# A change to a kernel

A Trainium2 kernel in raw Bass. Each change is traced through the code before it is run; then its result is given, and at the end why.

## The inputs

From the reference program:

~~~python
D_MODEL = 1024
BATCH = 1
SEQ = 2048
DEPTH = 1
HEAD_DIM = 64
ATTN_GROUPS = ((128, 1), (512, 4), (2048, 16))
N_ATTN_GROUPS = len(ATTN_GROUPS)
HEADS_PER_GROUP = 8
N_ATTN_HEADS = N_ATTN_GROUPS * HEADS_PER_GROUP
ATTN_OUT_WIDTH = HEADS_PER_GROUP * HEAD_DIM
QKV_WIDTH = 3 * N_ATTN_HEADS * HEAD_DIM
BLOCK = 128
REL_BUCKETS = 32
REL_MAX_DIST = 2048
SSM_WIDTH = D_MODEL // 2
SSM_GROUP = 16
SSM_GROUPS = SSM_WIDTH // SSM_GROUP
SSM_STATE = 64
IN_WIDTH = QKV_WIDTH + SSM_WIDTH + 2 * D_MODEL
N_EXPERTS = 32
TOP_K = 4
D_FF = D_MODEL
SWIGLU_LIMIT = 7.0
SWIGLU_ALPHA = 1.702
EPS = 1e-6
kernel_name = "hybrid_dilated_attn_s5_moe_block"
~~~

The reference program's inputs, by name, type and shape:

~~~text
x: float32 [1, 2048, 1024]
g_mix: float32 [1, 1024]
w_in: float32 [1, 1024, 7168]
q_gain: float32 [1, 3, 64]
k_gain: float32 [1, 3, 64]
rel_bias: float32 [32, 24]
ssm_a_re: float32 [1, 32, 64]
ssm_a_im: float32 [1, 32, 64]
ssm_log_dt: float32 [1, 32]
ssm_b_re: float32 [1, 32, 64, 16]
ssm_b_im: float32 [1, 32, 64, 16]
ssm_c_re: float32 [1, 32, 16, 64]
ssm_c_im: float32 [1, 32, 16, 64]
ssm_d: float32 [1, 512]
w_glu: float32 [1, 512, 512]
b_glu: float32 [1, 512]
w_attn_proj: float32 [1, 512, 1024]
w_ssm_proj: float32 [1, 512, 1024]
w_out: float32 [1, 1024, 1024]
g_ffn: float32 [1, 1024]
w_router: float32 [1, 1024, 32]
b_router: float32 [1, 32]
w_gate_up: float32 [1, 32, 1024, 2048]
b_gate_up: float32 [1, 32, 2048]
w_down: float32 [1, 32, 1024, 1024]
b_down: float32 [1, 32, 1024]
~~~

## The kernel

This version passes the check below. Parts that the changes do not touch are left out, as marked.

~~~python
from contextlib import ExitStack
import numpy as np
import concourse.bass as bass
from concourse import mybir
ALU = mybir.AluOpType
ACT = mybir.ActivationFunctionType
AX = mybir.AxisListType
F32 = mybir.dt.float32
F32R = mybir.dt.float32r
I32 = mybir.dt.int32
U32 = mybir.dt.uint32
ds = bass.ds
P = 128
D = 1024
KD = D // P
S = 2048
NT = S // P
DH = 64
GROUPS = ((128, 1), (512, 4), (2048, 16))
HG = 8
AW = HG * DH
NFT = AW // P
# ... lines 23 to 52 left out
    def sb(self, name, shape, dt=F32):
        return self.ctx.enter_context(self.nc.sbuf_tensor(f"{self.tag}_{name}", list(shape), dt))
# ... lines 55 to 84 left out
        t_ = Tools(nc, ctx, "cst")
# ... lines 86 to 101 left out
def project(nc, x, g_row, w_in, ident, u_d, qkv_d, gate_d):
# ... lines 103 to 110 left out
    with ExitStack() as ctx:
        t_ = Tools(nc, ctx, "prj")
# ... lines 113 to 132 left out
        before = [sum(k == Q for k in kinds[:n]) for n in range(len(kinds) + 1)]
# ... lines 134 to 138 left out
        with nc.Block() as block:
# ... lines 140 to 230 left out
            def _(act):
# ... lines 232 to 244 left out
                def high(b):
                    for h in range(2):
                        act.wait_ge(turned, 2 * b + h + 1)
                        act.activation(hh[:, 4 * h:4 * h + 4, b * P:(b + 1) * P],
                                       pt[h][:, :].rearrange("p (k n) -> p k n", k=4), ACT.Copy).then_inc(hh_ready, 1)
                def split(s):
# ... lines 251 to 257 left out
                    act.activation(wh[:, s % RING, :], raw[s % RAW][:, :], ACT.Copy).then_inc(wh_ready, 1)
                def leave(n):
# ... lines 260 to 268 left out
                    else:
# ... lines 270 to 273 left out
                        act.activation(ot[n % OR][:, :], po[n % OB][:, :],
                                       ACT.Sigmoid if kind == GATE else ACT.Copy).then_inc(o_ready, 1)
# ... lines 276 to 355 left out
def s5(nc, u_d, ident, prm, y_out):
# ... lines 357 to 366 left out
    with ExitStack() as ctx:
        t_ = Tools(nc, ctx, "s5")
# ... lines 369 to 396 left out
        with nc.Block() as block:
# ... lines 398 to 422 left out
            def _(pool):
# ... lines 424 to 430 left out
                def build(p, z, free):
# ... lines 432 to 444 left out
                    for (a, b, c, d), dst, off, n, op in (
# ... lines 446 to 450 left out
                        pool.tensor_tensor(dst[z][:, 0, off:off + n * SC], tmp[0][:, 0:n * SC], tmp[1][:, 0:n * SC], op[0])
                        last = pool.tensor_tensor(dst[z][:, 1, off:off + n * SC], tmp[2][:, 0:n * SC],
# ... lines 453 to 525 left out
            def _(act):
# ... lines 527 to 530 left out
                def save_inputs(p, z):
                    act.wait_ge(t8, p + 1)
                    act.activation(u8[z][:, :], ps_8[:, :], ACT.Copy).then_inc(acts, 1)
                    act.wait_ge(tin, p + 1)
                    act.activation(inT[z][:, :, :], ps_in[:, 0:2 * P].rearrange("p (r n) -> p r n", r=2),
                                   ACT.Copy).then_inc(acts, 1)
# ... lines 537 to 648 left out
                    dve.wait_ge(scanned, p + 1)
                with dve.Fori(0, PAIRS // 2) as i:
                    for z in range(2):
                        scan(2 * i + z, z)
                for n in range(HC * TS):
                    k, j = divmod(n, TS)
                    dve.wait_ge(yt_ready, n + 1)
                    first = k * P * TS + j
                    dve.tensor_copy(yT[:, :, first:first + (P - 1) * TS + 1:TS],
                                    ps_u[n % 2][:, :].rearrange("p (f n) -> p f n", f=SW // P)).then_inc(yt_saved, 1)
def bucket_onehot():
    hot = np.zeros((BUCKETS + 1, len(GROUPS), STEPS_W), np.float32)
    exact = BUCKETS // 2
    for g, (window, dilation) in enumerate(GROUPS):
        steps = 2 * P - 1 - np.arange(STEPS_W)
        inside = (steps >= 0) & (steps <= window // dilation)
        dist = np.clip(steps, 0, None) * dilation
        far = exact + (np.log(np.maximum(dist, 1).astype(np.float32) / exact) / np.log(MAX_DIST / exact)
                       * (BUCKETS - exact)).astype(np.int32)
        bucket = np.where(dist < exact, dist, np.minimum(far, BUCKETS - 1))
        hot[bucket[inside], g, np.nonzero(inside)[0]] = 1.0
        hot[BUCKETS, g] = np.where(inside, 0.0, MASKED)
    return hot
def bias_tables(nc, rel_bias, onehot, rows_d, bias, jflip):
    NG, NH = len(GROUPS), len(GROUPS) * HG
    with ExitStack() as ctx:
        t_ = Tools(nc, ctx, "bia")
        rel = t_.sb("rel", [BUCKETS + 1, NH])
        hot = t_.sb("hot", [BUCKETS + 1, NG, STEPS_W])
        rows = t_.sb("rows", [HG, NG, STEPS_W])
        hank = t_.sb("hank", [P, NH, 2 * P])
        pr = [t_.ps(f"pr{g}") for g in range(NG)]
        pf = [t_.ps(f"pf{n}") for n in range(4)]
        loaded, negated, rows_ready, rows_saved, rows_out, hank_in, flipped, saved = t_.sems(
            "loaded negated rows_ready rows_saved rows_out hank_in flipped saved")
        with nc.Block() as block:
            @block.sync
            def _(sp):
                sp.dma_start(rel[0:BUCKETS, :], rel_bias).then_inc(loaded, 16)
                sp.dma_start(hot[:, :, :], onehot).then_inc(loaded, 16)
                sp.wait_ge(rows_saved, NG)
                sp.dma_start(rows_d.rearrange("(g h) s -> h g s", g=NG), rows[:, :, :]).then_inc(rows_out, 16)
                sp.wait_ge(rows_out, 16)
                shifted = bass.AP(rows_d.tensor, rows_d.offset, [[1, P], [STEPS_W, NH], [1, 2 * P]])
                sp.dma_start(hank[:, :, :], shifted).then_inc(hank_in, 16)
            @block.vector
            def _(dve):
                dve.memset(rel[BUCKETS:BUCKETS + 1, :], 1.0)
                dve.wait_ge(loaded, 32)
                dve.tensor_scalar(rel[0:BUCKETS, :], rel[0:BUCKETS, :], -1.0, None, ALU.mult).then_inc(negated, 1)
                for g in range(NG):
                    dve.wait_ge(rows_ready, g + 1)
                    dve.tensor_copy(rows[:, g, :], pr[g][0:HG, 0:STEPS_W]).then_inc(rows_saved, 1)
                for n in range(NH // 2):
                    dve.wait_ge(flipped, n + 1)
                    dve.tensor_copy(bias[:, 2 * n:2 * n + 2, :],
                                    pf[n % 4][:, :].rearrange("p (h k) -> p h k", h=2)).then_inc(saved, 1)
            @block.tensor
            def _(pe):
                pe.wait_ge(negated, 1)
                for g in range(NG):
                    pe.matmul(pr[g][0:HG, 0:STEPS_W], rel[:, g * HG:(g + 1) * HG], hot[:, g, :], start=True,
                              stop=True).then_inc(rows_ready, 1)
                pe.wait_ge(hank_in, 16)
                for n in range(NH // 2):
                    if n >= 4:
                        pe.wait_ge(saved, n - 3)
                    pe.matmul(pf[n % 4][:, :], jflip[:, :],
                              hank[:, 2 * n:2 * n + 2, :].rearrange("p h k -> p (h k)"), start=True,
                              stop=True).then_inc(flipped, 1)
def attention(nc, qkv_d, q_gain, k_gain, bias, ident, att_d):
    NB = 6
    AO = 4
    blocks = [(0, b * P, 1, b == 0) for b in range(NT)]
    blocks += [(1, b * 4 * P + r, 4, b == 0) for r in range(4) for b in range(NT // 4)]
    blocks += [(2, r, 16, True) for r in range(16)]
    NBL = len(blocks)
    PB = HG // 2
    NU = NBL * PB
    with ExitStack() as ctx:
# ... lines 729 to 735 stand in the diff
        ppT = [t_.sb(f"ppT{z}", [P, 2, 2 * P]) for z in range(3)]
        ao = [t_.sb(f"ao{z}", [P, HG, RW]) for z in range(AO)]
        sb = [t_.ps(f"s{z}", (P, 2, 2 * P)) for z in range(3)]
        tb = [t_.ps(f"t{z}", (P, 2, 2 * P)) for z in range(2)]
        ob = [t_.ps(f"o{z}") for z in range(2)]
        qk = t_.ps("qk", (P, NFT, P))
        blk_in = [t_.sem(f"blk_in{r}") for r in range(NB)]
        ao_out = [t_.sem(f"ao_out{z}") for z in range(AO)]
        (gain_in, gain_ready, zeros, q_turned, q_ready, k_turned, k_ready, k_kept, s_mm, s_read, p_ready, t_mm, pt_ready, pv_mm,
         o_saved) = t_.sems("gain_in gain_ready zeros q_turned q_ready k_turned k_ready k_kept s_mm s_read p_ready t_mm "
                            "pt_ready pv_mm o_saved")
        def first(n):
            return P if blocks[n][3] else 0
        def goes_on(n):
            return n < NBL and not blocks[n][3]
        kept = [sum(goes_on(m + 1) for m in range(n)) for n in range(NBL + 1)]
        with nc.Block() as block:
            @block.sync
            def _(sp):
                for h in range(2):
                    for dst, src in zip(gains, (q_gain, k_gain)):
                        sp.dma_start(dst[DH * h:DH * (h + 1), :], src).then_inc(gain_in, 16)
                def load(n):
                    g, row, step, _ = blocks[n]
                    if n >= NB:
                        sp.wait_ge(pv_mm, PB * (n - NB + 2))
                    sp.dma_start(blk[n % NB][:, :, :], qkv_d[g, row:row + (P - 1) * step + 1:step, :, :]).then_inc(
                        blk_in[n % NB], 16)
                for n in range(NB - 1):
                    load(n)
                for n in range(NBL):
                    if n + NB - 1 < NBL:
                        load(n + NB - 1)
                    g, row, step, _ = blocks[n]
                    sp.wait_ge(o_saved, n + 1)
                    sp.dma_start(att_d[g, row:row + (P - 1) * step + 1:step, :],
                                 ao[n % AO][:, :, :].rearrange("p h w -> p (h w)")).then_inc(ao_out[n % AO], 16)
                for z in range(AO):
                    sp.wait_ge(ao_out[z], 16 * len(range(z, NBL, AO)))
            @block.gpsimd
# ... lines 776 to 787 stand in the diff
                    pe.wait_ge(blk_in[n % NB], 16 * (n // NB) + 16)
                    if n:
                        pe.wait_ge(k_ready, n)
                    for f in range(NFT):
                        last = pe.transpose(qk[:, f, :], blk[n % NB][:, 0, f * P:(f + 1) * P], ident[:, :])
                    last.then_inc(q_turned, 1)
                def turn_k(n):
                    pe.wait_ge(q_ready, 2 * n + 2)
                    for f in range(NFT):
                        last = pe.transpose(qk[:, f, :], blk[n % NB][:, 1, f * P:(f + 1) * P], ident[:, :])
                    last.then_inc(k_turned, 1)
                def scores(u):
                    n, j = divmod(u, PB)
                    off = first(n)
                    if j == 0:
                        pe.wait_ge(k_ready, n + 1)
                        if not off:
                            pe.wait_ge(k_kept, kept[n])
# ... lines 806 to 812 stand in the diff
                    n = u // PB
                    pe.wait_ge(p_ready, 2 * u + 2)
                    if u >= 2:
                        pe.wait_ge(pt_ready, u - 1)
                    for e in range(2):
                        for k in range(first(n) // P, 2):
                            last = pe.transpose(tb[u % 2][:, e, k * P:(k + 1) * P], pp[u % 3][:, e, k * P:(k + 1) * P],
                                                ident[:, :])
                    last.then_inc(t_mm, 1)
                def values(u):
                    n, j = divmod(u, PB)
                    k0 = first(n) // P
                    pe.wait_ge(pt_ready, u + 1)
                    if j == 0 and n >= 2:
                        pe.wait_ge(o_saved, n - 1)
                    for e in range(2):
                        cols = slice((2 * j + e) * DH, (2 * j + e + 1) * DH)
                        for k in range(k0, 2):
                            last = pe.matmul(ob[n % 2][:, cols], ppT[u % 3][:, e, k * P:(k + 1) * P],
                                             blk[(n - 1 + k) % NB][:, 2, cols], start=(k == k0), stop=(k == 1))
                    last.then_inc(pv_mm, 1)
                turn_q(0)
                turn_k(0)
                for step in range(NU + 3):
                    n, j = divmod(step, PB)
                    if step < NU:
                        scores(step)
                    if n + 1 < NBL:
                        if j == 1:
                            turn_q(n + 1)
                        elif j == 2:
                            turn_k(n + 1)
                    if 0 <= step - 2 < NU:
                        turn_p(step - 2)
                    if 0 <= step - 3:
                        values(step - 3)
            @block.scalar
            def _(act):
                act.wait_ge(zeros, 2)
                def save_q(n):
                    act.wait_ge(q_turned, n + 1)
                    for e in range(2):
                        rows = slice(DH * e, DH * e + DH)
                        act.activation(qz[n % 2][rows, e:HG:2, :], qk[rows, :, :], ACT.Copy).then_inc(q_ready, 1)
                def probabilities(u):
                    n, j = divmod(u, PB)
                    off = first(n)
                    for e in range(2):
                        h = 2 * j + e
                        act.wait_ge(s_read, 2 * u + e + 1)
                        if e == 0 and u >= 3:
                            act.wait_ge(t_mm, u - 2)
                        act.activation(pp[u % 3][:, e, off:], sc[u % 3][:, e, off:], ACT.Exp, bias=ao[n % AO][:, h, DH:DH + 1],
                                       scale=-1.0, accum_out=ao[n % AO][:, h, DH + 1:DH + 2]).then_inc(p_ready, 1)
                def save_o(n):
# ... lines 868 to 877 stand in the diff
                        save_o(n - 1)
                save_o(NBL - 1)
            @block.vector
            def _(dve):
                dve.wait_ge(gain_in, 64)
                dve.scalar_tensor_tensor(gains[1][:, :], gains[0][:, :], -(DH ** -0.5), gains[1][:, :], ALU.mult,
                                         ALU.mult).then_inc(gain_ready, 1)
                dve.wait_ge(gain_ready, 1)
# ... lines 886 to 892 stand in the diff
                    off = first(n)
                    if j == 0 and n >= AO:
                        dve.wait_ge(ao_out[n % AO], 16 * (n // AO))
                    dve.wait_ge(s_mm, u + 1)
                    if u >= 3:
                        dve.wait_ge(p_ready, 2 * (u - 3) + 2)
                    for e in range(2):
                        h = 2 * j + e
                        dve.tensor_tensor_reduce(sc[u % 3][:, e, off:], sb[u % 3][:, e, off:],
                                                 bias[:, HG * blocks[n][0] + h, off:], 1.0, MASKED, ALU.add, ALU.min,
                                                 ao[n % AO][:, h, DH:DH + 1]).then_inc(s_read, 1)
                def save_p(u):
                    off = first(u // PB)
                    dve.wait_ge(t_mm, u + 1)
                    if u >= 3:
                        dve.wait_ge(pv_mm, u - 2)
                    dve.tensor_copy(ppT[u % 3][:, :, off:], tb[u % 2][:, :, off:]).then_inc(pt_ready, 1)
                save_k(0)
                for step in range(NU + 2):
                    n, j = divmod(step, PB)
                    if step < NU:
                        add_bias(step)
                    if j == 2 and n + 1 < NBL:
                        save_k(n + 1)
                    if step >= 2:
                        save_p(step - 2)
def mix(nc, ident, yT_d, att_d, gate_d, w_glu, b_glu, w_a, w_s, mixed_d):
    KA = AW // P
    NO = D // P
    NG = len(GROUPS)
    STEPS = 8
    GR, MR, OB = 3, 3, 4
    with ExitStack() as ctx:
        t_ = Tools(nc, ctx, "mix")
        ring = [t_.sb(f"ring{r}", [P, 2, CH]) for r in range(GR)]
        gh, gl = (t_.sb(n, [P, KA, SW], F32R) for n in ("gh", "gl"))
        wah, wal, wsh, wsl = (t_.sb(n, [P, KA, D], F32R) for n in ("wah", "wal", "wsh", "wsl"))
        bg = t_.sb("bg", [P, KA])
        y = t_.sb("y", [P, KA, CH])
        yh, yl, ah, al = ([t_.sb(f"{n}{z}", [P, KA, CH], F32R) for z in range(2)] for n in ("yh", "yl", "ah", "al"))
        sg = [t_.sb(f"sg{z}", [P, CH]) for z in range(2)]
        mx = [t_.sb(f"mx{r}", [P, CH]) for r in range(MR)]
        tb = [t_.sb(f"tb{z}", [P, CH]) for z in range(2)]
        a = [[t_.sb(f"a{z}{g}", [P, HG, RW]) for g in range(NG)] for z in range(2)]
        low, den, rden = (t_.sb(n, [P, HG]) for n in ("low", "den", "rden"))
        dif, wgt, part = (t_.sb(n, [P, NG, HG]) for n in ("dif", "wgt", "part"))
        comb = [t_.sb(f"comb{z}", [P, AW]) for z in range(2)]
        m1, m2 = (t_.sb(n, [P, AW]) for n in ("m1", "m2"))
        pg = [t_.ps(f"g{z}") for z in range(2)]
        pt = [t_.ps(f"t{z}", (P, NFT, P)) for z in range(2)]
        po = [t_.ps(f"o{z}") for z in range(OB)]
        ring_in = [t_.sem(f"ring_in{r}") for r in range(GR)]
        a_in = [t_.sem(f"a_in{z}") for z in range(2)]
        mx_out = [t_.sem(f"mx_out{r}") for r in range(MR)]
        (bg_in, y_in, wh_ready, wl_ready, yh_ready, yl_ready, glu_mm, sig, gated, y2h_ready, y2l_ready, step, added,
         dif_ready, w_ready, combined, turned, ah_ready, al_ready, mm, weighed_a, weighed_b, mx_ready) = t_.sems(
            "bg_in y_in wh_ready wl_ready yh_ready yl_ready glu_mm sig gated y2h_ready y2l_ready step added "
            "dif_ready w_ready combined turned ah_ready al_ready mm weighed_a weighed_b mx_ready")
        pieces = [(gh, gl, w_glu, 2 * n) for n in range(KA // 2)]
        pieces += [(wsh, wsl, w_s, k) for k in range(KA)] + [(wah, wal, w_a, k) for k in range(KA)]
        NP = len(pieces)
        def piece(dst, n):
            h, l, _, k = pieces[n]
            t = (h, l)[dst]
            return t[:, k:k + 2, :].rearrange("p k n -> p (k n)") if n < KA // 2 else t[:, k, :]
        def flat(t):
            return t[:, :, :].rearrange("p k n -> p (k n)")
        with nc.Block() as block:
            @block.sync
            def _(sp):
                def load_piece(n):
                    src, k = pieces[n][2:]
                    if n >= GR:
                        sp.wait_ge(wl_ready, n - GR + 1)
                    src = src[:, k:k + 2, :] if n < KA // 2 else src[:, k, :].rearrange("p (h n) -> p h n", h=2)
                    sp.dma_start(ring[n % GR][:, :, :], src).then_inc(ring_in[n % GR], 16)
                def load_gates(t):
                    c, o = divmod(t, NO)
                    r = (NP + t) % GR
                    if t < GR:
# ... lines 973 to 1009 left out
            def _(pe):
                def turn(n):
# ... lines 1012 to 1014 left out
                    for f in range(NFT):
# ... lines 1016 to 1058 left out
            def _(act):
                def split_weights(n):
                    act.wait_ge(ring_in[n % GR], 16 * (n // GR) + 16)
                    act.activation(piece(0, n), ring[n % GR][:, :, :].rearrange("p k n -> p (k n)"), ACT.Copy).then_inc(
                        wh_ready, 1)
                def split_y(c):
# ... lines 1065 to 1067 left out
                    act.activation(flat(yh[c % 2]), flat(y), ACT.Copy).then_inc(yh_ready, 1)
                def gate(c):
# ... lines 1070 to 1075 left out
                    act.activation(flat(yh[c % 2]), flat(y), ACT.Copy).then_inc(y2h_ready, 1)
# ... lines 1077 to 1079 left out
                def save(n):
                    act.wait_ge(turned, n + 1)
                    act.activation(ah[n // NBLK % 2][:, :, n % NBLK * P:(n % NBLK + 1) * P], pt[n % 2][:, :, :],
                                   ACT.Copy).then_inc(ah_ready, 1)
# ... lines 1084 to 1209 left out
def route(nc, x, mixed_d, w_out, g_row, w_router, b_router, empty_slots, ident, upper, ones, acc_d, h2_d, slots_d,
          table_d):
    with ExitStack() as ctx:
        t_ = Tools(nc, ctx, "rt")
# ... lines 1214 to 1234 left out
        both, upto, before = (t_.sb(n, [P, 2 * NE]) for n in ("both", "upto", "before"))
# ... lines 1236 to 1252 left out
        with nc.Block() as block:
# ... lines 1254 to 1269 left out
            def _(act):
# ... lines 1271 to 1284 left out
                def save(t):
                    for h in range(2):
# ... lines 1287 to 1289 left out
                        act.activation(h2T[:, 4 * h:4 * h + 4, :], pt[h][:, :].rearrange("p (k n) -> p k n", k=4),
                                       ACT.Copy).then_inc(h2T_ready, 1)
# ... lines 1292 to 1295 left out
                def split(t, i, z, first=False):
# ... lines 1297 to 1299 left out
                    act.activation(mh[z][:, :], mt[z][:, :], ACT.Copy).then_inc(mh_ready, 1)
# ... lines 1301 to 1307 left out
                for n in range(2):
                    act.wait_ge(w_in[n], 16)
                    act.activation(wh[:, half[n], :].rearrange("p k n -> p (k n)"),
                                   w[:, half[n], :].rearrange("p k n -> p (k n)"), ACT.Copy).then_inc(wh_ready, 1)
# ... lines 1312 to 1511 left out
def experts(nc, ident, w_gu, b_gu, w_down, b_down, h2_d, acc_d, slots_d, table_d):
# ... lines 1513 to 1515 left out
    with ExitStack() as ctx:
        t_ = Tools(nc, ctx, "ex")
# ... lines 1518 to 1549 left out
        with nc.Block() as block:
# ... lines 1551 to 1687 left out
            def _(act):
                n0, n = numbers(act)
                def split_gate_up(i, f, free=None):
# ... lines 1691 to 1693 left out
                    act.activation(flat(wgh[f % 2][:, :, :, :]), flat(wg[f % RAW][:, :, :, :]), ACT.Copy).then_inc(
                        wgh_ready, 1)
                def split_down(i, f, free=None):
# ... lines 1697 to 1699 left out
                    act.activation(wdh[f % 2][:, :], wd[f % RAW][:, :], ACT.Copy).then_inc(wdh_ready, 1)
                def save_x(i, nb):
                    for b in range(nb):
                        g, h = divmod(b, 2)
                        act.wait_ge(turned, B6 * i + b + 1)
                        act.activation(xh[:, 4 * h:4 * h + 4, g * P:(g + 1) * P],
                                       gu[b % 2][:, :].rearrange("p (k n) -> p k n", k=4),
                                       ACT.Copy).then_inc(xh_ready, counts_for(b, nb))
                def tile(i, size):
                    for f in range(NF):
                        act.wait_ge(clip, NF * i + f + 1)
                        act.activation(sg[f % 2][:, 0:size], t1[f % 2][:, 0:size], ACT.Sigmoid, scale=ALPHA).then_inc(sig, 1)
# ... lines 1712 to 1851 left out
~~~

## The check

Each version is built for the chip and then run in the instruction-level simulator with its race detector on. The run must end, and the outputs must be finite and agree with the reference within bounds. A version can fail by a data race, a semaphore race, a deadlock, NaN or inf, wrong values, a read of memory that it has not written, or a refusal by the build. The simulator fills memory that was never written with NaN and refuses most reads of bytes that still belong to an earlier tile. The race detector takes semaphore waits and drains, with what follows from them, as order. Queue order serves between TensorE's matmuls and transposes, except in the row-tile case below; on another engine it does not order a compute instruction's write after an earlier compute instruction's read, whatever the distance. It also counts as data races, when nothing orders them, two engines on one PSUM bank and 32-partition quadrant, reads included; two matmuls from different row tiles of one tiling mode into one bank and quadrant; and two Pool instructions in which different Q7 cores both read or both write the same 16 partitions, the cores being counted from each operand's start partition. A wait on an engine's compute instruction covers its earlier compute instructions. Most reads of SBUF or PSUM bytes last written under another tensor's name are refused, padding included.

## Change 1, to the kernel above

~~~diff
--- before.py
+++ after.py
@@ -729,7 +729,7 @@
         t_ = Tools(nc, ctx, "att")
         blk = [t_.sb(f"blk{r}", [P, 3, AW]) for r in range(NB)]
         qz = [t_.sb(f"qz{z}", [P, HG, P]) for z in range(2)]
-        kT = [t_.sb(f"kT{z}", [P, NFT, 2 * P]) for z in range(2)]
+        kT = [t_.sb(f"kT{z}", [P, NFT, 2 * P]) for z in range(3)]
         gains = [t_.sb(f"gain{n}", [P, len(GROUPS)]) for n in "qk"]
         sc = [t_.sb(f"sc{z}", [P, 2, 2 * P]) for z in range(3)]
         pp = [t_.sb(f"pp{z}", [P, 2, 2 * P]) for z in range(3)]
@@ -776,12 +776,6 @@
             def _(pool):
                 for z in range(2):
                     pool.memset(qz[z][:, :, :], 0.0).then_inc(zeros, 1)
-                for n in range(NBL):
-                    if goes_on(n + 1):
-                        pool.wait_ge(k_ready, n + 1)
-                        if n:
-                            pool.wait_ge(s_mm, PB * n)
-                        pool.tensor_copy(kT[(n + 1) % 2][:, :, 0:P], kT[n % 2][:, :, P:2 * P]).then_inc(k_kept, 1)
             @block.tensor
             def _(pe):
                 def turn_q(n):
@@ -806,7 +800,7 @@
                     if u >= 3:
                         pe.wait_ge(s_read, 2 * (u - 3) + 2)
                     for e in range(2):
-                        last = pe.matmul(sb[u % 3][:, e, off:], qz[n % 2][:, 2 * j + e, :], kT[n % 2][:, j, off:],
+                        last = pe.matmul(sb[u % 3][:, e, off:], qz[n % 2][:, 2 * j + e, :], kT[n % 3][:, j, off:],
                                          start=True, stop=True)
                     last.then_inc(s_mm, 1)
                 def turn_p(u):
@@ -868,10 +862,16 @@
                     act.wait_ge(pv_mm, PB * (n + 1))
                     act.activation(ao[n % AO][:, :, 0:DH], ob[n % 2][:, :].rearrange("p (h d) -> p h d", h=HG),
                                    ACT.Copy).then_inc(o_saved, 1)
+                def keep_k(n):
+                    act.wait_ge(k_ready, n + 1)
+                    act.activation(kT[(n + 1) % 3][:, :, 0:P], kT[n % 3][:, :, P:2 * P], ACT.Copy).then_inc(k_kept, 1)
                 save_q(0)
+                keep_k(0)
                 for u in range(NU):
                     n, j = divmod(u, PB)
                     probabilities(u)
+                    if j == 2 and goes_on(n + 2):
+                        keep_k(n + 1)
                     if j == 1 and n + 1 < NBL:
                         save_q(n + 1)
                     if j == 3 and n:
@@ -886,7 +886,7 @@
                 def save_k(n):
                     g = blocks[n][0]
                     dve.wait_ge(k_turned, n + 1)
-                    dve.tensor_scalar(kT[n % 2][:, :, P:2 * P], qk[:, :, :], gains[1][:, g:g + 1], None,
+                    dve.tensor_scalar(kT[n % 3][:, :, P:2 * P], qk[:, :, :], gains[1][:, g:g + 1], None,
                                       ALU.mult).then_inc(k_ready, 1)
                 def add_bias(u):
                     n, j = divmod(u, PB)
~~~

### Trace

1. Hunks in order.
- `kT` goes from two to three tensors of [P, 4, 256] fp32, 4096 bytes per partition each.
- The Pool loop is removed: its `k_ready` wait, its `s_mm` wait, the copy and the `k_kept` increment.
- `scores` reads `kT[n % 3]`.
- The ScalarE stream gains `keep_k`: a wait on `k_ready`, a copy of columns P:2P of slot n%3 into 0:P of slot (n+1)%3, and a `k_kept` increment. It is called once before the loop, then at j == 2 when `goes_on(n + 2)`.
- `save_k` writes `kT[n % 3]`.

2. Block list and counts. Blocks 0..15 are group 0 (first at 0), 16..31 are group 1 (first at 16, 20, 24, 28), and 32..47 are group 2 (all first). NBL = 48, NU = 192. `keep_k(m)` should exist exactly when `goes_on(m + 1)`. `keep_k(0)` is unconditional and `goes_on(1)` is true. At block n the call is `keep_k(n + 1)` under `goes_on(n + 2)`, the same condition with m = n+1. At n = 46 and 47, `goes_on(48)` and `goes_on(49)` are false through `n < NBL`. The total is 15 + 12 = 27 copies, issued in rising m.

3. Does `pe.wait_ge(k_kept, kept[n])` cover the right copy? `kept[1]` = 1 is `keep_k(0)`. `kept[15]` = 15 ends with `keep_k(14)`. `kept[17]` = 16: `keep_k(15)` is skipped and the 16th copy is `keep_k(16)`, issued at u = 62. `kept[31]` = 27 is `keep_k(30)`. Each is the copy that fills 0:P of that block's slot. ScalarE is now the only incrementer of `k_kept` in the printed code, so no mixture of increments can meet the wait.

4. Slots agree: `keep_k(n)` writes (n+1)%3, `scores(n + 1)` reads (n+1)%3, and `save_k(n + 1)` fills P:2P of it. Block 16 uses kT[1] and is first, so `off` = P and the stale 0:P is not read. Blocks 32..47 likewise. Block 2 is the first reader of kT[2]: 0:P comes from `keep_k(1)` and P:2P from `save_k(2)`, both awaited. No unwritten read appears.

5. Is the source of `keep_k(n)` ready? `act.wait_ge(k_ready, n + 1)` is met by `save_k(n)`, whose increments come only from the VectorE stream in order. The bytes that the preceding `keep_k(n - 1)` wrote in that slot are columns 0:P, disjoint from the P:2P now read, so there is no same-engine read-after-write.

6. The removed Pool wait `s_mm >= PB * n` guarded the overwritten 0:P against old matmuls. Is it replaced? `keep_k(n)` overwrites slot (n+1)%3, last read by `scores` of block n-2. For n >= 1 it is issued after `probabilities(4(n-1)+2)`, which waits `s_read` for both halves of that unit; VectorE's `add_bias` for that unit waited `s_mm >= 4(n-1)+3`.
- n = 3: u = 10, s_mm >= 11, and block 1 ended at 8.
- n = 16: u = 62, s_mm >= 63, and block 14 ended at 60.
- n = 30: u = 118, s_mm >= 119, and block 28 ended at 116.

The wait is on completed reads of PSUM that themselves followed completed matmuls, so the order follows from semaphores, not queue position. With two slots the last reader would have been block n-1, not finished at that point; three slots remove that.

7. Copy against copy: `keep_k(n - 3)` wrote the same bytes, when it exists. Block n-2's matmuls waited for it through `k_kept`, and step 6 orders those before `keep_k(n)`. The write-after-write pair is ordered. If it was skipped, an older copy is covered the same way.

8. Can `save_k(n + 3)` overwrite P:2P while `keep_k(n)` still reads? No wait on `k_kept` stands in VectorE. `save_k(n + 3)` is issued at step 4(n+2)+2 = 4n+10, after `add_bias(4n + 10)`, which waits `p_ready >= 2(4n+7)+2`, thus `probabilities(4n + 7)` complete. `keep_k(n)` stands on ScalarE after `probabilities(4n - 2)`, far earlier, and a wait on an engine's compute instruction covers its earlier compute instructions. For n = 0: `save_k(3)` at step 10 waits `p_ready >= 16`, and `keep_k(0)` precedes unit 0. Closed by `dve.wait_ge(p_ready, 2 * (u - 3) + 2)`.

9. `save_k(n + 3)` against matmuls reading block n: the same `add_bias` waits `s_mm >= 4n+11`, above 4n+4. Closed.

10. Deadlock at the start. ScalarE: `save_q(0)` needs `turn_q(0)`, then `keep_k(0)` needs `k_ready` 1. `turn_k(0)` needs `q_ready` 2, given by `save_q(0)` before `keep_k(0)`. VectorE `save_k(0)` then runs without needing more from ScalarE. `scores(0)` needs only `k_ready` 1. No cycle.

11. Middle trip, n = 5. ScalarE at u = 22 does `probabilities(22)`, then `keep_k(6)` waits `k_ready` 7. That is `save_k(6)` at VectorE step 22 after `add_bias(22)`, whose `p_ready` wait is 40, i.e. unit 19, already issued. `save_k(6)` needs `turn_k(6)` at PE step 22, which needs `q_ready` 14 from `save_q(6)` at ScalarE u = 21. Before it PE does `turn_p(19)` and `values(18)`, needing `p_ready` 40 and `pt_ready` 19, from units already passed. `scores(24)` waits `kept[6]` = 6, that is `keep_k(5)` from u = 18. Nothing waits on `keep_k(6)` before `scores(28)`. Then `save_o(4)` at u = 23 needs `pv_mm` 20, `values(19)` at PE step 22, which waits on `pt_ready` 20 from VectorE step 21. No cycle.

12. Last trips: `keep_k(30)` at u = 118 is the last copy. In blocks 30..47 the ScalarE order equals the old one, and `k_kept` has no further unmet value.

13. Pool now holds only the two memsets. Are the `qz` zeros still ordered? `act.wait_ge(zeros, 2)` precedes `save_q`, and PE reads `qz` only after `q_ready` waits in `turn_k`. These lines did not depend on the removed loop.

14. Operand legality: the copy is SBUF to SBUF, fp32, [128, 4, 128] on both sides, starting at partition 0, in the argument form of the other `ACT.Copy` calls. The Trainium skill's ScalarE page lists a plain copy as engine work. PSUM is untouched, so no bank conflict is added. Values pass unscaled.

15. Space: blk 36864, qz 8192, kT 12288, sc/pp/ppT 18432, ao 8448 if RW is 66, bias 24576, about 109 KB. The Trainium skill gives about 208 KiB usable, so 4 KiB more fits; small outer tensors are unseen.

16. Weighing: no fault found. The riskiest access is `keep_k(n)` overwriting 0:P without its own `s_mm` wait; it is closed by `act.wait_ge(s_read, 2 * u + e + 1)` on top of `dve.wait_ge(s_mm, u + 1)` with three slots. The matching risk, `save_k` over the copy's source, is closed by the `p_ready` wait. The forecast is that the version passes.

Verdict before the run: it passes the check (chance of passing: 95 in 100).

### Result

The version passed the check.

## Why change 1 passed

A near version failed with a data race:

~~~text
PsumBankConflict: PSUM bank conflict (core 0): Activation READ(att_qk) and the earlier DVE READ(att_qk) both use PSUM bank 7, partitions 0-31, and nothing orders them: the earlier instruction is DVE instruction #1417 and engine Activation is only synchronized with DVE instructions through #1416.
[cut]
~~~

From that version to this one:

~~~diff
--- before.py
+++ after.py
@@ -783,6 +783,4 @@
                     if n:
                         pe.wait_ge(k_ready, n)
-                    if kept[n]:
-                        pe.wait_ge(k_kept, kept[n])
                     for f in range(NFT):
                         last = pe.transpose(qk[:, f, :], blk[n % NB][:, 0, f * P:(f + 1) * P], ident[:, :])
@@ -866,10 +864,6 @@
                                    ACT.Copy).then_inc(o_saved, 1)
                 def keep_k(n):
-                    g = blocks[n][0]
-                    act.wait_ge(k_turned, n + 1)
-                    if n == 0:
-                        act.wait_ge(gain_ready, 1)
-                    act.activation(kT[(n + 1) % 3][:, :, 0:P], qk[:, :, :], ACT.Copy, scale=gains[1][:, g:g + 1]).then_inc(
-                        k_kept, 1)
+                    act.wait_ge(k_ready, n + 1)
+                    act.activation(kT[(n + 1) % 3][:, :, 0:P], kT[n % 3][:, :, P:2 * P], ACT.Copy).then_inc(k_kept, 1)
                 save_q(0)
                 keep_k(0)
~~~

The riskiest place is where ScalarE copies keys that VectorE also handles. In this version `keep_k` waits `k_ready`, which `save_k` raises when its `tensor_scalar` out of `qk` is complete, and then reads `kT[n % 3][:, :, P:2 * P]` in SBUF.

The near version waited `k_turned` (and, for n = 0, `gain_ready`, which VectorE raises before `save_k(0)`) and read `qk[:, :, :]` in PSUM. `save_k` waits the same `k_turned` and reads the same bank, so nothing ordered the two reads. The message gives Activation READ and DVE READ of `att_qk` on bank 7, with Activation synchronized only through DVE #1416, not #1417. It names no code lines; `keep_k` against `save_k` is the likely pair. The deciding rule, in the message and on the skill's PSUM page, counts two engines' reads of one bank and quadrant as a collision. `save_q` still reads `qk` on ScalarE, but `turn_q` first waits `k_ready, n`.

The removed Pool wait on `s_mm` is replaced by three slots. `keep_k(n)` overwrites the slot of block n-2 and follows `probabilities(4n - 2)`. Its `s_read` wait rests on `dve.wait_ge(s_mm, u + 1)`, so s_mm is at least 4n-1, while block n-2 ended at 4n-4. `save_k(n + 3)` is held off the copy's source by the `p_ready` wait in `add_bias`.

On a chip. No chip run of this version is shown, and a pass in the simulator leaves that open.

The trace in hindsight. The forecast was right. Step 6 decided it: recounted, `keep_k(3)` stands at u = 10 with s_mm at least 11 against block 1's end at 8, and `keep_k(30)` at u = 118 with 119 against 116. Step 8 closed the copy's source through `p_ready`, and step 5 named the `k_ready` wait. Step 14 noted that the copy leaves PSUM alone, which is what separates it from the near version, though the trace did not examine a ScalarE read of `qk`. Step 15 guessed RW as 66 and left outer tensors unseen; the pass settles that the space suffices.

To carry over. When a copy moves to an engine that may read PSUM, check whether its source bank is read by another engine under the same wait; waiting for that reader's completion, or reading its SBUF result after that wait, keeps the two reads free of a collision. When a slot-reuse wait is dropped for an extra slot, recount the last reader's semaphore value against what the new engine has already waited for.
